# A change to a kernel

A Trainium2 kernel in raw Bass. Each change is traced through the code before it is run; then its result is given, and at the end why.

## The inputs

From the reference program:

~~~python
D_MODEL = 1024
BATCH = 1
SEQ = 512
DEPTH = 2
POOL_GROUPS = 4
POOL_WINDOWS = (2, 4, 8, 16)
POOL_WIDTH = 3 * D_MODEL // 8
POOL_GROUP_DIM = POOL_WIDTH // POOL_GROUPS
CONV_WIDTH = 3 * D_MODEL // 8
HEAD_DIM = 64
DIL_CONFIGS = ((128, 1), (512, 4), (2048, 16))
HEADS_PER_GROUP = 4
ATTN_HEADS = HEADS_PER_GROUP * len(DIL_CONFIGS)
ATTN_WIDTH = ATTN_HEADS * HEAD_DIM
ATTN_OUT_WIDTH = HEADS_PER_GROUP * HEAD_DIM
ROT_DIM = HEAD_DIM // 4
ROPE_THETA = 500000.0
QUERY_BLOCK = 128
N_BRANCHES = 3
IN_SPLITS = (POOL_WIDTH, CONV_WIDTH, CONV_WIDTH, CONV_WIDTH, ATTN_WIDTH, ATTN_WIDTH, ATTN_WIDTH, N_BRANCHES * D_MODEL)
IN_WIDTH = POOL_WIDTH + 3 * CONV_WIDTH + 3 * ATTN_WIDTH + N_BRANCHES * D_MODEL
MEM_LEN = 256
MEM_HEADS = 4
MEM_HEAD_DIM = D_MODEL // 8
MEM_WIDTH = MEM_HEADS * MEM_HEAD_DIM
D_FF = ((8 * D_MODEL // 3 + 127) // 128) * 128
CONV_K = 3
RMS_EPS = 1e-6
GRID_W = 64
CTX_LEN = 256
ROPE_THETA_2 = 10000.0
ROPE_FREQS = HEAD_DIM // 4
A_HEADS = 8
def setup_inputs(seed=0):
    out = dict(first_inputs(seed))
    for name, value in second_inputs(seed + 1).items():
        if name != "x":
            out[name + "_2"] = value
    return out
def setup_inputs(seed=0):
    import zlib
    import numpy as np
    out = dict(_drawn_inputs(seed))
    spreads = {}
    factors = {'b_mod_2': 2.853,
     'norm_g_2': 4.641,
     'qk_norm_a_2': 8.0,
     'diff_lambda_2': 5.485,
     'diff_subln_2': 8.0,
     'sink_c_2': 8.0,
     'rpb_d_2': 8.0}
    for name, (base, spread) in spreads.items():
        noise = np.random.default_rng([zlib.crc32(name.encode()), seed]).standard_normal(out[name].shape)
        drawn = base * np.exp(spread * noise) if base else spread * noise
        out[name] = __import__('jax').numpy.asarray(drawn.astype(out[name].dtype))
    for name, factor in factors.items():
        out[name] = (out[name] * factor).astype(out[name].dtype)
    return out
~~~

## The kernel

This version passes the check below. Parts that the changes do not touch are left out, as marked.

~~~python
from contextlib import ExitStack, contextmanager
import concourse.bass as bass
from concourse import mybir
ALU = mybir.AluOpType
ACT = mybir.ActivationFunctionType
AX = mybir.AxisListType
F32 = mybir.dt.float32
F32R = mybir.dt.float32r
I32 = mybir.dt.int32
P = 128
DEPTH = 2
D = 1024
KB = D // P
T = 512
TC = 256
TA = T + TC
HD = 64
EPS = 1e-6
POOL = 3
HEADS = 4
# ... lines 21 to 34 left out
MODS = 6 * KB
MOD_UNITS = DEPTH * MODS
# ... lines 37 to 43 left out
TURN_PARTS = (6.28125, 0.0019350051879882812, 3.0199159819e-07)
MAGIC = 1.5 * 2 ** 23
# ... lines 46 to 51 stand in the diff
    def __init__(self, *names):
        self.n = {name: 0 for name in names}
        self.var = {name: 0 for name in names}
    def at(self, name, more=0):
        return self.n[name] + more + self.var[name]
    def add(self, name, k=1):
        self.n[name] += k
    @contextmanager
    def loop(self, eng, count, **per):
        n0, v0 = dict(self.n), dict(self.var)
        with eng.Fori(0, count) as i:
            for name, k in per.items():
                self.var[name] = i * k + self.var[name]
            yield i
        for name in self.n:
            moved = self.n[name] - n0[name]
            assert moved == per.get(name, 0), (name, moved, per)
            self.n[name] = n0[name] + count * moved
            self.var[name] = v0[name]
def build(nc, stream, modw, crow, x, mem, params1, positions, consts, poolw, masks, ctx, params2, cvec, small2, rope2, band, rpb, out):
    with ExitStack() as stack:
        def sem(name):
            return stack.enter_context(nc.semaphore(name))
        top = [0]
        def place(name, shape, dt=F32, at=None):
            size = 1
            for s in shape[1:]:
                size *= s
            if at is None:
                at = top[0]
                top[0] += -(-size // 8) * 8
            return nc.alloc_sbuf_tensor_at(name, shape, dt, offset=base0 + 4 * at)
# ... lines 84 to 89 left out
        COL = place("COL", [P, 16])
# ... lines 91 to 94 left out
        MX = place("MX", [P, 8])
        MR = place("MR", [P, TC])
# ... lines 97 to 99 left out
        X = place("X", [P, KB, T])
        S0 = top[0]
        SCR_N = 4608
        top[0] += SCR_N
        SQ = place("SQ", [P, 2, TA], at=S0)
        ACC = place("ACC", [P, TA], at=S0 + 2 * TA)
        RS = place("RS", [P, TA], at=S0 + 3 * TA)
        TMP = place("TMP", [P, 2, TA], at=S0 + 4 * TA)
        Z = top[0]
# ... lines 109 to 111 left out
        ZU = Z + 2 * KB * T
# ... lines 113 to 128 left out
        PB = place("PB", [P, 2, TA], at=S0)
# ... lines 130 to 135 left out
        MEM = place("MEM", [P, KB, TC], at=ZU + 2 * KB * T)
# ... lines 137 to 152 left out
        at2 = [Z]
# ... lines 154 to 160 left out
        CTX = place2("CTX", [P, KB, TC])
        PAR2 = place2("PAR2", [P, 2 * KB * 4 + MOD_UNITS + 8 + P])
        NG = PAR2[:, 0:2 * KB * 4].rearrange("p (l g k) -> p l g k", l=DEPTH, g=4)
        BMOD = PAR2[:, 2 * KB * 4:2 * KB * 4 + MOD_UNITS]
        QKG = PAR2[:, 2 * KB * 4 + MOD_UNITS:2 * KB * 4 + MOD_UNITS + 8]
        HEAD_ONES = PAR2[:, 2 * KB * 4 + MOD_UNITS + 8:2 * KB * 4 + MOD_UNITS + 8 + P]
# ... lines 167 to 174 left out
        at_u2 = at2[0]
        U2 = place2("U2", [P, IN2, TA])
# ... lines 177 to 180 left out
        BIAS = place2("BIAS", [P, 2, BW])
        BAND = place2("BAND", [P, BW])
        ZERO = place2("ZERO", [P, TC])
# ... lines 184 to 188 left out
        Y2 = place("Y2", [P, KB, TA], at=at_u2 + 2 * KB * TA)
# ... lines 190 to 192 left out
        u4, tail = at_u2 + 4 * TA, at_u2 + IN2 * TA
        FIRST = dict(ptl=place("PTL_1", [P, 2, 6, 2, P], F32R, at=hi4), qh=place("QH_1", [P, TA], F32R, at=lo4),
                     ql=place("QL_1", [P, TA], F32R, at=lo4 + TA), kh=place("KH_1", [P, TA], F32R, at=lo4 + 2 * TA),
                     vh=place("VH_1", [P, TA], F32R, at=lo4 + 3 * TA), kl=place("KL_1", [P, TA], F32R, at=tail),
                     vl=place("VL_1", [P, TA], F32R, at=tail + TA))
        SECOND = dict(ptl=place("PTL_2", [P, 2, 6, 2, P], F32R, at=at_u2), qh=place("QH_2", [P, TA], F32R, at=u4),
# ... lines 199 to 212 stand in the diff
            return PS[:, b, 0:n]
        landed = [sem(f"landed{s}") for s in range(RAW_SLOTS)]
        raw_used = [sem(f"raw_used{s}") for s in range(RAW_SLOTS)]
        split_ready, units_done = sem("split_ready"), sem("units_done")
        taken = [sem("taken0"), sem("taken1")]
        consts_in, mem_in, pool_in, stored = sem("consts_in"), sem("mem_in"), sem("pool_in"), sem("stored")
        passed = sem("passed")
        tables_ready, sin_ready, ang_ready = sem("tables_ready"), sem("sin_ready"), sem("ang_ready")
        x_ready, sq_ready, sq_taken = sem("x_ready"), sem("sq_ready"), sem("sq_taken")
        stat_done, root_ready = sem("stat_done"), sem("root_ready")
# ... lines 223 to 226 left out
        pt_done, pts_ready, o_done, o_taken, ot_done = sem("pt_done"), sem("pts_ready"), sem("o_done"), sem("o_taken"), sem("ot_done")
        mem_ready, layer_ready = sem("mem_ready"), sem("layer_ready")
        merge_done = sem("merge_done")
        conv_ready, silu_ready = sem("conv_ready"), sem("silu_ready")
        rows_in, in2, bias_in, sv_ready = sem("rows_in"), sem("in2"), sem("bias_in"), sem("sv_ready")
        modw_in = [sem(f"modw_in{s}") for s in range(4)]
        crow_in, crow_ready, mod_used = sem("crow_in"), sem("crow_ready"), sem("mod_used")
        mod_done, mod_taken, lam_ready, y_ready = sem("mod_done"), sem("mod_taken"), sem("lam_ready"), sem("y_ready")
# ... lines 235 to 241 stand in the diff
        steps = 4 + 16 + 2
        uses = MIX_IN // 2 + 2 * KB + KB // 2 + KB // 2 + HEADS // 2 + HEADS // 2 + FF + KB // 2
        LAYER = {
            "pe": dict(units=UNITS_1, use0=uses, use1=uses, lo=3 * KB + 2 * POOL + 2 + KB + HEADS + FF, sqt=6 * (KB - 1), pool=16,
# ... lines 246 to 251 left out
        block = stack.enter_context(nc.Block())
# ... lines 253 to 256 left out
        def _(sp):
            sp.dma_start(X[:], x).then_inc(consts_in, 16)
            sp.dma_start(PAR[:], params1).then_inc(consts_in, 16)
            sp.dma_start(CV[:], cvec).then_inc(consts_in, 16)
            sp.dma_start(IDENT[:], consts[:, 0:P]).then_inc(consts_in, 16)
            sp.dma_start(ONES[:], consts[:, P:2 * P]).then_inc(consts_in, 16)
            sp.dma_start(COL[:], consts[:, 2 * P:2 * P + 16]).then_inc(consts_in, 16)
            sp.dma_start(INV16[:].rearrange("p a b -> p (a b)"), consts[:, 2 * P + 16:2 * P + 64]).then_inc(consts_in, 16)
# ... lines 265 to 271 stand in the diff
                for s in range(RAW_SLOTS):
                    sp.wait_ge(raw_used[s], i)
                    sp.dma_start(RAW[:, s:s + 1, :], stream[bass.ds(i * RAW_SLOTS + s, 1), :, :].rearrange("u p n -> p u n")).then_inc(landed[s], 16)
            sp.wait_ge(x_ready, DEPTH * 3 * KB + DEPTH * 2 * KB)
            sp.dma_start(out.rearrange("(k p) t -> p k t", p=P), X[:]).then_inc(stored, 16)
            sp.wait_ge(stored, 16)
# ... lines 278 to 301 left out
        def _(pe):
# ... lines 303 to 328 left out
            def statistics(n):
                m.add("sqt", KB - 1)
                pe.wait_ge(sq_taken, m.at("sqt"))
                for c0 in range(0, n, T):
                    c1 = min(c0 + T, n)
# ... lines 334 to 402 left out
                def values(n):
                    jj, r, rows = head(n)
                    for b in range(6):
                        g = max(b - 3, 0)
                        vb = b if b < 4 else r
                        v = U[:, C_V + 2 * g + jj, vb * P + rows.start:vb * P + rows.stop]
                        last = nc.tensor.matmul(PS[:, 6 + n % 2, 0:HD], PTS[:, n % 2, b * P:(b + 1) * P], v, start=b == 0, stop=b == 5)
                    last.then_inc(o_done, 1)
# ... lines 411 to 524 left out
            def heads(bufs, full, diff):
                nq = 6 if full else 4
                kh, kl, qh, ql, vh, vl, ptl = (bufs[n] for n in ("kh", "kl", "qh", "ql", "vh", "vl", "ptl"))
                m.add("qks")
                pe.wait_ge(qk_staged, m.at("qks"))
                def keys(qb):
                    return range(6) if qb < 4 else range(4, 6)
                def scores(n):
                    half, qb = (n % 2, n // 2) if diff else (n // nq, n % nq)
# ... lines 534 to 536 left out
                    for k0, k1 in ((0, T), (T, TA)) if qb < 4 else ((T, TA),):
                        for x, (lq, rk) in enumerate(((qh, kh), (qh, kl), (ql, kh))):
                            last = nc.tensor.matmul(FLAT[:, o:o + k1 - k0], lq[rows, q], rk[rows, k0:k1], start=x == 0, stop=x == 2)
                        o += k1 - k0
                    last.then_inc(s_done, 1)
                def transposed(src, qb):
# ... lines 543 to 563 stand in the diff
                scores(0)
                scores(1)
                if diff:
                    for qb in range(nq):
# ... lines 568 to 571 left out
                                scores(n + 2)
                        m.add("comb")
# ... lines 574 to 586 stand in the diff
                    last.then_inc(stat_done, 1)
                    return
                for n in range(2 * nq):
                    m.add("sc")
                    pe.wait_ge(scaled, m.at("sc"))
                    if n:
                        pe.wait_ge(ptl_ready, m.at("ptl"))
                    transposed(PB[:, n % 2, :], n % nq)
                    m.add("ptl")
                    if n + 2 < 2 * nq:
# ... lines 597 to 606 stand in the diff
                        m.add("vtr")
                        pe.wait_ge(vt_ready, m.at("vtr"))
# ... lines 609 to 613 left out
            for l in range(DEPTH):
# ... lines 615 to 618 left out
                chunk2(H2HI, H2LO, True, ready=True)
                chunk2(H2HI, H2LO, True)
# ... lines 621 to 632 stand in the diff
                    with m.loop(pe, 4, qks=1, sc=12, ptl=12, lo=6):
                        heads(FIRST, True, False)
                    m.add("qks")
                    pe.wait_ge(lo_ready, m.at("lo"))
                    pe.sem_inc(passed, 1)
# ... lines 638 to 669 left out
        def _(act):
# ... lines 671 to 687 left out
            def squares(src, n):
                for k in range(KB):
                    dst = square_slot(k)
# ... lines 691 to 709 stand in the diff
                A(dst, src, ACT.Copy).then_inc(hi_ready, 1)
            def norm_high(n=T):
                for k in range(KB):
                    high(HHI[:, k, :], TMP[:, k % 2, 0:n])
            def attention(count, kblocks, source, scale):
                n_keys = kblocks * P
# ... lines 716 to 721 left out
                for n in range(count):
# ... lines 723 to 726 left out
                    A(PTS[:, n % 2, 0:n_keys], FLAT[:, 4 * T:4 * T + n_keys], ACT.Copy).then_inc(pts_ready, 1)
            act.dma_start(MEM[:], mem).then_inc(mem_in, 16)
# ... lines 729 to 731 left out
            A(RT[:], SIN[:], ACT.Sin, scale=0.5).then_inc(sin_ready, 1)
            A(COS[:], SIN[:], ACT.Sin).then_inc(sin_ready, 1)
# ... lines 734 to 745 stand in the diff
                m.add("layer")
                act.wait_ge(layer_ready, m.at("layer"))
                act.dma_start(POOLW[:], poolw[bass.ds(m.at("layer", -1), 1), :, :, :].rearrange("l p b n -> p (l b) n")).then_inc(pool_in, 16)
# ... lines 749 to 795 left out
                for hh in range(HEADS):
                    m.add("otd")
                    act.wait_ge(ot_done, m.at("otd"))
                    A(OMHI[:, hh, :], bank(hh), ACT.Copy).then_inc(hi_ready, 1)
                def of_mo(k, dst, n):
                    if k % 2 == 0:
                        p = unit_wait()
# ... lines 803 to 809 stand in the diff
                squares(of_x, T)
                root(T)
# ... lines 812 to 825 left out
                def of_down(k, dst, n):
                    for u in range(k * MOD_CHUNK, (k + 1) * MOD_CHUNK):
                        if u >= 4:
                            act.wait_ge(mod_used, m.at("modu", u - 3))
                        act.dma_start(MODW[u % 4][:].unsqueeze(1), modw[bass.ds(m.at("layer", -1) * MOD_LAYER + u, 1), :, :].rearrange("u p n -> p u n")).then_inc(modw_in[u % 4], 16)
                    m.add("units", DOWN_UNITS)
# ... lines 832 to 841 stand in the diff
            act.dma_start(PAR2[:], params2).then_inc(in2, 16)
            act.dma_start(SM[:], small2.partition_broadcast(P)).then_inc(in2, 16)
            act.wait_ge(lam_ready, 1)
            A(LM[:, 2:4], LM[:, 0:2], ACT.Exp).then_inc(lam_ready, 1)
            def spans(full):
                return ((0, slice(0, T)), (1, slice(T, TA)))[:2 if full else 1]
            def squares_x(full, wait):
                for k in range(KB):
                    dst = square_slot(k)
                    if wait:
# ... lines 852 to 858 stand in the diff
                for k in range(KB):
                    m.add("val")
                    act.wait_ge(val_ready, m.at("val"))
# ... lines 862 to 874 left out
            def exps(n, n_keys, masked, sink):
# ... lines 876 to 879 left out
                src = PB[:, n % 2, 0:n_keys] if masked else FLAT[:, 2 * (n % 2) * T:2 * (n % 2) * T + n_keys]
                A(PB[:, n % 2, 0:n_keys], src, ACT.Exp, bias=MX[:, 2 + n % 2:3 + n % 2], scale=HD ** -0.5,
                  accum_out=DEN[:, n % 2:n % 2 + 1]).then_inc(exp_done, 1)
            def transposed_high(par, q, n_keys):
# ... lines 884 to 890 stand in the diff
                def scale(n):
                    m.add("r")
                    act.wait_ge(r_ready, m.at("r"))
                    A(PB[:, n % 2, 0:n_keys(n)], PB[:, n % 2, 0:n_keys(n)], ACT.Identity, scale=MX[:, 4 + n % 2:5 + n % 2]).then_inc(scaled, 1)
                def output(i):
                    m.add("o")
                    act.wait_ge(o_done, m.at("o"))
                    half, c = i // (nq // 2), i % (nq // 2) * 2 * P
                    rows = slice(half * HD, half * HD + HD)
                    A(H2HI[rows, block, c:c + 2 * P], PS[rows, 6 + i % 2:7 + i % 2, 0:2 * P], ACT.Copy).then_inc(hi_ready, 1)
                last = 2 * nq - 1
                exps(0, n_keys(0), masked, sink and sink(0))
                scale(0)
                for n in range(last + 1):
                    if n < last:
# ... lines 906 to 916 stand in the diff
                    return TA if qb < 4 else TC
                def output(i):
# ... lines 919 to 931 stand in the diff
                        for n in (2 * qb + 2, 2 * qb + 3):
# ... lines 933 to 945 stand in the diff
            def second_qk(j):
                return (SECOND["qh"], U2[:, bass.ds(j + 6, 1), :]), (SECOND["kh"], U2[:, bass.ds(j + 10, 1), :])
            def first_heads(full, masked, sink=None):
# ... lines 949 to 960 left out
            for l in range(DEPTH):
# ... lines 962 to 970 left out
                if l:
                    act.dma_start(BAND[:], band[:, 0:BW]).then_inc(in2, 16)
                    act.dma_start(CMASK[:], band[:, BW:BW + HD]).then_inc(in2, 16)
                with m.loop(act, IN2 // 2, units=2, use0=1, use1=1) as i:
# ... lines 975 to 991 stand in the diff
                    act.wait_ge(rows_in, 16)
# ... lines 993 to 1012 stand in the diff
                squares_x(full, True)
                root(n2)
                norm_high2(l, 3, full)
                with m.loop(act, QUARTERS, units=2 * KB, use0=KB, use1=KB, val=KB):
                    with m.loop(act, KB // 2, units=2, use0=1, use1=1, val=2) as i:
                        for p in range(2):
# ... lines 1019 to 1022 left out
                            act.wait_ge(val_ready, m.at("val"))
                            A(GHI[:, bass.ds(2 * i + p, 1), 0:n2], TMP[:, p:p + 1, 0:n2], ACT.Copy).then_inc(hi_ready, 1)
                    m.add("units", KB)
                    m.add("use0", KB // 2)
                    m.add("use1", KB // 2)
                def of_y3(k, dst, n):
# ... lines 1029 to 1035 stand in the diff
        def _(dve):
            m = Marks(*MARKS)
# ... lines 1038 to 1041 left out
            STT = nc.vector.scalar_tensor_tensor
            def par(c):
# ... lines 1044 to 1054 left out
            def sq_arrived(k):
                m.add("sq", 2 if k == 1 else 1)
                dve.wait_ge(sq_ready, m.at("sq"))
            def y_arrived(k):
                for j in ((0, 1) if k == 1 else (k,)):
                    m.add(f"use{j % 2}")
                for p in range(2) if k == 1 else (k % 2,):
                    dve.wait_ge(taken[p], m.at(f"use{p}", 1))
# ... lines 1063 to 1070 stand in the diff
                TT(dst, src, hi.bitcast(F32), ALU.subtract).then_inc(lo_ready, 1)
            def norm_apply(gain):
                for k in range(KB + 1):
                    if k < KB:
                        dve.drain()
                        STT(TMP[:, k % 2, 0:T], X[:, k, :], par(gain + k), RS[:, 0:T], ALU.mult, ALU.mult).then_inc(val_ready, 1)
# ... lines 1077 to 1126 left out
            dve.drain()
            for k in range(KB):
# ... lines 1129 to 1136 stand in the diff
            m.add("layer")
            with m.loop(dve, DEPTH, **LAYER["dve"]):
                nc.vector.tensor_copy(PL[:], PAR[:, bass.ds(m.at("layer", -1), 1), :]).then_inc(layer_ready, 1)
# ... lines 1140 to 1201 left out
                def maximum(n):
                    r = n // 2 % 4
                    c0 = 2 * (n % 2) * T
# ... lines 1205 to 1258 left out
                def maximum_m(n):
                    c0 = 2 * (n % 2) * T
# ... lines 1261 to 1314 left out
            for p in range(2):
                TTR(RT2[:, 0:HD], SM[:, 2 * p * HD:(2 * p + 1) * HD], SM[:, (2 * p + 1) * HD:(2 * p + 2) * HD], 1.0, 0.0, ALU.mult, ALU.add, LM[:, p:p + 1])
# ... lines 1317 to 1323 stand in the diff
            dve.drain()
            TS(LM[:, 4:5], LM[:, 4:5], -LAMBDA0, None, ALU.add)
            nc.vector.memset(DEN[:], 0.0).then_inc(mod_taken, 1)
# ... lines 1327 to 1390 left out
            def negative_max(n, n_keys, bias=None, sink=None):
                c0 = 2 * (n % 2) * T
# ... lines 1393 to 1407 left out
            def transposed_low(bufs, par, q, n_keys):
                m.add("pts")
                dve.wait_ge(pts_ready, m.at("pts"))
                b = n_keys // P
                TT(bufs["ptl"][:, par, 0:b, q, :], FLAT[:, 4 * T:4 * T + n_keys].rearrange("p (b n) -> p b n", n=P),
                   PTH[:, par, 0:b, q, :].bitcast(F32), ALU.subtract).then_inc(ptl_ready, 1)
            def heads(bufs, full, block, following, bias=None, sink=None, after_scores=None):
                nq = 6 if full else 4
                def n_keys(n):
                    return TA if n % nq < 4 else TC
                def maximum(n):
                    half, qb = n // nq, n % nq
                    negative_max(n, n_keys(n), bias and bias(half, qb), sink and sink(half))
                def inverse(n):
                    m.add("exp")
                    dve.wait_ge(exp_done, m.at("exp"))
                    d = DEN[:, n % 2:n % 2 + 1]
                    if sink is not None:
                        TT(d, d, ES[:, n % 2:n % 2 + 1], ALU.add)
                        dve.drain()
                    nc.vector.reciprocal(MX[:, 4 + n % 2:5 + n % 2], d).then_inc(r_ready, 1)
                def output(i):
                    m.add("hi")
                    dve.wait_ge(hi_ready, m.at("hi"))
                    half, c = i // (nq // 2), i % (nq // 2) * 2 * P
                    rows = slice(half * HD, half * HD + HD)
                    TT(H2LO[rows, block, c:c + 2 * P], PS[rows, 6 + i % 2:7 + i % 2, 0:2 * P], H2HI[rows, block, c:c + 2 * P].bitcast(F32),
                       ALU.subtract).then_inc(lo_ready, 1)
                last = 2 * nq - 1
                maximum(0)
                maximum(1)
                inverse(0)
                for n in range(last + 1):
                    if n < last:
                        inverse(n + 1)
                    if n == last - 1:
                        low_parts(following, "qkh", qk_high, qk_staged)
                    transposed_low(bufs, n // 2 % 2, n % 2, n_keys(n))
                    if n + 2 <= last:
# ... lines 1447 to 1454 stand in the diff
                def n_keys(qb):
                    return TA if qb < 4 else TC
                for n in range(2):
                    negative_max(n, TA)
                for qb in range(6):
# ... lines 1460 to 1463 left out
                    TS(MX[:, 5:6], MX[:, 5:6], LM[:, 4:5], None, ALU.mult).then_inc(r_ready, 1)
                    dve.drain()
                    if qb < 5:
# ... lines 1467 to 1483 stand in the diff
                TT(H2LO[:, block, :], OF[:].unsqueeze(1), H2HI[:, block, :].bitcast(F32), ALU.subtract).then_inc(lo_ready, 1)
                dve.drain()
            def second_qk(j):
                return ((SECOND["ql"], U2[:, bass.ds(j + 6, 1), :], SECOND["qh"]), (SECOND["kl"], U2[:, bass.ds(j + 10, 1), :], SECOND["kh"]))
# ... lines 1488 to 1494 left out
            for l in range(DEPTH):
# ... lines 1496 to 1509 left out
                for c in range(5) if l else range(6, 14):
                    m.n[f"use{c % 2}"] = use[c % 2] + c // 2 + 1
                    dve.wait_ge(taken[c % 2], m.at(f"use{c % 2}", 1))
                    turn(c)
                for p in range(2):
                    m.n[f"use{p}"] = use[p] + IN2 // 2
# ... lines 1516 to 1531 stand in the diff
                    with m.loop(dve, 4, qkh=1, s=12, exp=12, pts=12, hi=6) as j:
                        heads(FIRST, True, bass.ds(j, 1), first_q(j))
                    low_parts(second_qk(0), "qkh", qk_high, qk_staged)
                    m.add("sc", 4 * 12)
                    with m.loop(dve, 4, qkh=1, vh=1, s=12, exp=12, sc=6, pts=6, root=1, hi=1) as j:
                        second_v(j)
                        heads_diff(bass.ds(j + 4, 1), second_qk(j + 1))
# ... lines 1539 to 1544 stand in the diff
                            nc.vector.tensor_copy(SK[:, 2 + half:3 + half], SINK8[:, bass.ds(j + 4 * half, 1)])
                        dve.drain()
# ... lines 1547 to 1553 stand in the diff
                        dve.wait_ge(bias_in, m.at("bias"))
                        for h in range(2):
                            STT(BIAS[:, h, :].rearrange("p (d c) -> p d c", c=HD), BIAS[:, h, :].rearrange("p (d c) -> p d c", c=HD), HD ** 0.5,
                                CMASK[:].unsqueeze(1).to_broadcast([P, DR, HD]), ALU.mult, ALU.add)
# ... lines 1558 to 1563 stand in the diff
                root_inverse(n2)
                residual2(l, 2, full)
# ... lines 1566 to 1597 left out
def kernel(**inputs):
# ... lines 1599 to 1602 left out
    f4 = np.float32
# ... lines 1604 to 1641 left out
    par = np.stack([np.concatenate([columns(a[n][l]) for n in (
        "norm_mix_pre", "norm_mix_post", "norm_mem_pre", "norm_mem_post", "norm_memkv", "norm_ffn_pre", "norm_ffn_post",
        "pool_scale", "conv_b_w", "conv_ffn_w")], axis=1) for l in range(DEPTH)], axis=1)
    gq, gk = (np.tile(a["qk_norm_a_2"][0, i], 2)[:, None] for i in range(2))
    params2 = np.concatenate([columns(a["norm_g_2"]), columns(a["b_mod_2"]), gq, gk, columns(a["diff_subln_2"]), gq, gq, gq, gq, gk,
# ... lines 1647 to 1654 stand in the diff
        diag[:, g * gd:(g + 1) * gd, g * gd:(g + 1) * gd] = a["pool_w"][:, g]
    poolw = np.stack([diag[:, k * P:(k + 1) * P, c * P:(c + 1) * P] for c, k in (
# ... lines 1657 to 1714 left out
~~~

## The check

Each version is built for the chip and then run in the instruction-level simulator with its race detector on. The run must end, and the outputs must be finite and agree with the reference within bounds. A version can fail by a data race, a semaphore race, a deadlock, NaN or inf, wrong values, a read of memory that it has not written, or a refusal by the build. The simulator fills memory that was never written with NaN and refuses most reads of bytes that still belong to an earlier tile. The race detector takes semaphore waits and drains, with what follows from them, as order. Queue order serves between TensorE's matmuls and transposes, except in the row-tile case below; on another engine it does not order a compute instruction's write after an earlier compute instruction's read, whatever the distance. It also counts as data races, when nothing orders them, two engines on one PSUM bank and 32-partition quadrant, reads included; two matmuls from different row tiles of one tiling mode into one bank and quadrant; and two Pool instructions in which different Q7 cores both read or both write the same 16 partitions, the cores being counted from each operand's start partition. A wait on an engine's compute instruction covers its earlier compute instructions. Most reads of SBUF or PSUM bytes last written under another tensor's name are refused, padding included.

## Change 1, to the kernel above

~~~diff
--- before.py
+++ after.py
@@ -46,6 +46,7 @@
 PI_IN = 3.1415925
 DR = 14
 BW = DR * HD
+BIAS_HEADS = 2 * HEADS + 2
 RAW_SLOTS = 4
 SLOTS = 2
 class Marks:
@@ -199,14 +200,15 @@
                       ql=place("QL_2", [P, TA], F32R, at=u4 + TA), kh=place("KH_2", [P, TA], F32R, at=tail),
                       kl=place("KL_2", [P, TA], F32R, at=tail + TA), vh=place("VH_2", [P, TA], F32R, at=tail + 2 * TA),
                       vl=place("VL_2", [P, TA], F32R, at=at2[0] - TA))
-        COMB = place("COMB", [P, 2, TA], at=S0 + 4 * TA)
-        OF = place("OF", [P, TA], at=at_u2 + 2 * TA)
-        OSQ = place("OSQ", [P, TA], at=at_u2 + 3 * TA)
-        bias_rows = nc.dram_tensor("bias_rows", (2 * HEADS * (DR + 1), HD, 2 * HD - 1), F32).ap()
+        COMB = place("COMB", [P, TA], at=tail + 3 * TA)
+        OF = place("OF", [P, TA], at=tail + 4 * TA)
+        OSQ = place("OSQ", [P, TA], at=tail + 5 * TA)
+        assert tail + 6 * TA <= at2[0] - TA
+        bias_rows = nc.dram_tensor("bias_rows", (BIAS_HEADS * (DR + 1), HD, 2 * HD - 1), F32).ap()
         def skewed(half):
             row = HD * (2 * HD - 1)
             return bass.AP(tensor=bias_rows.tensor, offset=(1 - half) * row + HD - 1,
-                           ap=[[(DR + 1) * row, 2 * HEADS], [2 * HD - 2, HD], [row, DR], [1, HD]])
+                           ap=[[(DR + 1) * row, BIAS_HEADS], [2 * HD - 2, HD], [row, DR], [1, HD]])
         PS = stack.enter_context(nc.psum_tensor("PS", [P, 8, T], F32))
         FLAT = PS[:].rearrange("p b n -> p (b n)")
         def bank(b, n=T):
@@ -235,7 +237,7 @@
         relu_ready, ss_ready, root_row, hsq_ready = sem("relu_ready"), sem("ss_ready"), sem("root_row"), sem("hsq_ready")
         bias_used, sub_ready, root_sub = sem("bias_used"), sem("sub_ready"), sem("root_sub")
         qk_high, qk_staged, v_high, v_staged = sem("qk_high"), sem("qk_staged"), sem("v_high"), sem("v_staged")
-        of_taken = sem("of_taken")
+        of_taken, head_sum, head_normed, mr_ready = sem("of_taken"), sem("head_sum"), sem("head_normed"), sem("mr_ready")
         r_ready, scaled, combined, ptl_ready = sem("r_ready"), sem("scaled"), sem("combined"), sem("ptl_ready")
         MARKS = ("of", "qkh", "qks", "vh", "vs", "r", "sc", "comb", "ptl", "modw", "crow", "modu", "raw", "modd", "modt", "relu", "ss", "rr", "y", "hsq", "bias", "in2", "units", "use0", "use1", "consts", "mem", "pool", "x", "sq", "sqt", "stat", "root", "val", "hi", "lo", "pooled", "mixed",
                  "vt", "vtr", "roped", "s", "max", "exp", "pt", "pts", "o", "ot", "otk", "gate", "merge", "conv", "silu", "layer", "otd")
@@ -265,7 +267,7 @@
             sp.dma_start(MASK0[:], masks[:, 0:T + 3]).then_inc(consts_in, 16)
             sp.dma_start(MASK12[:], masks[:, T + 3:T + 3 + 2 * P]).then_inc(consts_in, 16)
             sp.dma_start(SIN[:].bitcast(I32), positions.partition_broadcast(P)).then_inc(consts_in, 16)
-            sp.dma_start(bias_rows, rpb.rearrange("h d w -> (h d) w").unsqueeze(1).to_broadcast([2 * HEADS * (DR + 1), HD, 2 * HD - 1])).then_inc(rows_in, 16)
+            sp.dma_start(bias_rows, rpb.rearrange("h d w -> (h d) w").unsqueeze(1).to_broadcast([BIAS_HEADS * (DR + 1), HD, 2 * HD - 1])).then_inc(rows_in, 16)
             for s in range(RAW_SLOTS):
                 sp.dma_start(RAW[:, s, :], stream[s, :, :]).then_inc(landed[s], 16)
             with sp.Fori(1, n_units // RAW_SLOTS) as i:
@@ -543,21 +545,25 @@
                     for b in range(len(keys(qb))):
                         last = nc.tensor.transpose(FLAT[:, 4 * T + b * P:4 * T + (b + 1) * P], src[:, b * P:(b + 1) * P], IDENT[:])
                     last.then_inc(pt_done, 1)
-                def values(i):
-                    par = 0 if diff else i % 2
-                    if diff:
+                def values(i, part):
+                    par = i % 2
+                    ks = keys(2 * i % nq)
+                    if part:
+                        pass
+                    elif diff:
                         m.add("of")
                         if i >= 2:
                             pe.wait_ge(of_taken, m.at("of", -2))
                     else:
                         m.add("lo")
                         pe.wait_ge(lo_ready, m.at("lo", -2))
-                    ks = keys(2 * i % nq)
-                    for b, kb in enumerate(ks):
+                    half = len(ks) // 2
+                    for b, kb in list(enumerate(ks))[part * half:(part + 1) * half]:
                         for x, (lv, rp) in enumerate(((vh, PTH), (vh, ptl), (vl, PTH))):
                             last = nc.tensor.matmul(PS[:, 6 + i % 2, 0:2 * P], lv[:, kb * P:(kb + 1) * P], rp[:, par, b, :, :].rearrange("p q n -> p (q n)"),
                                                     start=b == 0 and x == 0, stop=b == len(ks) - 1 and x == 2)
-                    last.then_inc(o_done, 1)
+                    if part:
+                        last.then_inc(o_done, 1)
                 def v_in():
                     m.add("vs")
                     pe.wait_ge(v_staged, m.at("vs"))
@@ -574,13 +580,15 @@
                         pe.wait_ge(combined, m.at("comb"))
                         if qb:
                             pe.wait_ge(ptl_ready, m.at("ptl"))
-                        transposed(COMB[:, qb % 2, :], qb)
+                        transposed(COMB, qb)
                         m.add("ptl")
-                        if qb == 1:
+                        if qb == 2:
                             v_in()
-                        if qb % 2:
-                            pe.wait_ge(ptl_ready, m.at("ptl"))
-                            values(qb // 2)
+                        if qb >= 2:
+                            values(qb // 2 - 1, qb % 2)
+                    pe.wait_ge(ptl_ready, m.at("ptl"))
+                    for part in range(2):
+                        values(nq // 2 - 1, part)
                     pe.wait_ge(of_taken, m.at("of"))
                     for c0, c1 in ((0, T), (T, TA)):
                         last = nc.tensor.matmul(FLAT[:, 4 * T + c0:4 * T + c1], ONES[:], OSQ[:, c0:c1], start=True, stop=True)
@@ -597,10 +605,11 @@
                         scores(n + 2)
                     if n == 2 and bufs is SECOND:
                         v_in()
-                    if n % 2 == 0 and n:
-                        values(n // 2 - 1)
+                    if n >= 2:
+                        values(n // 2 - 1, n % 2)
                 pe.wait_ge(ptl_ready, m.at("ptl"))
-                values(nq - 1)
+                for part in range(2):
+                    values(nq - 1, part)
             def v_to_tokens(chunks_):
                 for n, c in enumerate(chunks_):
                     if n:
@@ -621,12 +630,16 @@
                 chunks2(IN2 - 2, H2HI, H2LO, True)
                 sets_idle()
                 if l == 0:
-                    with m.loop(pe, 5, hsq=1):
+                    pe.wait_ge(mod_taken, m.at("modt", 1))
+                    for c in range(5):
                         m.add("hsq")
                         pe.wait_ge(hsq_ready, m.at("hsq"))
+                        if c >= 2:
+                            pe.wait_ge(root_row, c - 1)
                         for c0, c1 in ((0, T), (T, TA)):
-                            last = nc.tensor.matmul(FLAT[:, 6 * T + c0:6 * T + c1], HEAD_ONES, SQ[:, 0, c0:c1], start=True, stop=True)
-                        last.then_inc(stat_done, 1)
+                            o = (4 + c % 2 * 2) * T
+                            last = nc.tensor.matmul(FLAT[:, o + c0:o + c1], HEAD_ONES, SQ[:, c % 2, c0:c1], start=True, stop=True)
+                        last.then_inc(head_sum, 1)
                     v_to_tokens([5] + list(range(14, 18)))
                     m.add("vs")
                     pe.wait_ge(v_staged, m.at("vs"))
@@ -691,19 +704,23 @@
                     src(k, dst, n)
                 first[0] = False
                 m.add("sqt", KB - 1)
-            def root(n):
+            def inverse_root(dst, src):
+                A(dst, src, ACT.Ln, bias=COL[:, 0:1])
+                act.drain()
+                return A(dst, dst, ACT.Exp, scale=-0.5)
+            def root(n, dst=None, src=None):
                 m.add("stat")
                 act.wait_ge(stat_done, m.at("stat"))
-                A(RS[:, 0:n], FLAT[:, 6 * T:6 * T + n], ACT.Sqrt, bias=COL[:, 0:1], scale=1.0 / D).then_inc(root_ready, 1)
+                inverse_root(RS[:, 0:n] if dst is None else dst, FLAT[:, 6 * T:6 * T + n] if src is None else src).then_inc(root_ready, 1)
             def of_y(k, dst, n):
                 p = unit_wait()
                 m.add(f"use{p}")
                 A(Y[:, k, :], bank(3 * p), ACT.Copy)
-                A(dst[:, 0:n], bank(3 * p), ACT.Square).then_inc(taken[p], 1)
+                A(dst[:, 0:n], bank(3 * p), ACT.Square, scale=D ** -0.5).then_inc(taken[p], 1)
             def of_x(k, dst, n):
                 m.add("x")
                 act.wait_ge(x_ready, m.at("x"))
-                A(dst[:, 0:n], X[:, k, :], ACT.Square).then_inc(sq_ready, 1)
+                A(dst[:, 0:n], X[:, k, :], ACT.Square, scale=D ** -0.5).then_inc(sq_ready, 1)
             def high(dst, src, sem_=None):
                 m.add("val")
                 act.wait_ge(val_ready, m.at("val"))
@@ -734,12 +751,13 @@
             act.wait_ge(mem_in, 16)
             act.wait_ge(tables_ready, 1)
             def of_mem(k, dst, n):
-                A(dst[:, 0:n], MEM[:, k, :], ACT.Square).then_inc(sq_ready, 1)
+                A(dst[:, 0:n], MEM[:, k, :], ACT.Square, scale=D ** -0.5).then_inc(sq_ready, 1)
             squares(of_mem, TC)
             root(TC)
             def of_x0(k, dst, n):
-                A(dst[:, 0:n], X[:, k, :], ACT.Square).then_inc(sq_ready, 1)
+                A(dst[:, 0:n], X[:, k, :], ACT.Square, scale=D ** -0.5).then_inc(sq_ready, 1)
             squares(of_x0, T)
+            act.wait_ge(mr_ready, 1)
             root(T)
             m.add("mem", 16)
             with m.loop(act, DEPTH, **LAYER["act"]):
@@ -803,7 +821,7 @@
                         m.add(f"use{p}")
                     p = (m.n["units"] - 1) % SLOTS
                     A(Y[:, k, :], bank(3 * p + k % 2), ACT.Copy)
-                    sq = A(dst[:, 0:n], bank(3 * p + k % 2), ACT.Square)
+                    sq = A(dst[:, 0:n], bank(3 * p + k % 2), ACT.Square, scale=D ** -0.5)
                     sq.then_inc(taken[p] if k % 2 else sq_ready, 1)
                 squares(of_mo, T)
                 root(T)
@@ -832,10 +850,10 @@
                     act.wait_ge(units_done, m.at("units"))
                     m.add(f"use{k % 2}")
                     A(Y[:, k, :], bank(3 * (k % 2)), ACT.Copy)
-                    A(dst[:, 0:n], bank(3 * (k % 2)), ACT.Square).then_inc(taken[k % 2], 1)
+                    A(dst[:, 0:n], bank(3 * (k % 2)), ACT.Square, scale=D ** -0.5).then_inc(taken[k % 2], 1)
                 squares(of_down, T)
+                root(T)
                 m.add("modu", MOD_LAYER)
-                root(T)
                 squares(of_x, T)
                 root(T)
             act.dma_start(CTX[:], ctx).then_inc(in2, 16)
@@ -852,7 +870,7 @@
                         m.add("x")
                         act.wait_ge(x_ready, m.at("x"))
                     for v, c in spans(full):
-                        last = A(dst[:, c], (CTX if v else X)[:, k, :], ACT.Square)
+                        last = A(dst[:, c], (CTX if v else X)[:, k, :], ACT.Square, scale=D ** -0.5)
                     last.then_inc(sq_ready, 1)
                 m.add("sqt", KB - 1)
             def norm_high2(l, part, full):
@@ -884,7 +902,14 @@
                 m.add("pt")
                 act.wait_ge(pt_done, m.at("pt"))
                 A(PTH[:, par, 0:n_keys // P, q, :], FLAT[:, 4 * T:4 * T + n_keys].rearrange("p (b n) -> p b n", n=P), ACT.Copy).then_inc(pts_ready, 1)
-            def heads(full, masked, block, following, sink=None):
+            def load_bias(j):
+                act.wait_ge(bias_used, m.at("bias", 1))
+                m.add("bias")
+                for h in range(2):
+                    for half in range(2):
+                        act.dma_start(BIAS[half * HD:(half + 1) * HD, h, :].rearrange("p (d c) -> p d c", c=HD),
+                                      skewed(half)[bass.ds(2 * j + h, 1), :, :, :].rearrange("h q d c -> (h q) d c")).then_inc(bias_in, 16)
+            def heads(full, masked, block, following, sink=None, biased=None):
                 nq = 6 if full else 4
                 def n_keys(n):
                     return TA if n % nq < 4 else TC
@@ -906,11 +931,14 @@
                         exps(n + 1, n_keys(n + 1), masked, sink and sink((n + 1) // nq))
                     if n == last - 1:
                         high_parts(following, qk_high)
+                        if biased is not None:
+                            load_bias(biased)
                     transposed_high(n // 2 % 2, n % 2, n_keys(n))
                     if n < last:
                         scale(n + 1)
-                    if n % 2 and n >= 3:
-                        output((n - 3) // 2)
+                    if n % 2 == 0 and n >= 4:
+                        output(n // 2 - 2)
+                output(nq - 2)
                 output(nq - 1)
             def heads_diff(block, following):
                 def n_keys(qb):
@@ -919,13 +947,13 @@
                     m.add("o")
                     act.wait_ge(o_done, m.at("o"))
                     A(OF[:, 2 * i * P:2 * (i + 1) * P], PS[:, 6 + i % 2, 0:2 * P], ACT.Copy)
-                    A(OSQ[:, 2 * i * P:2 * (i + 1) * P], PS[:, 6 + i % 2, 0:2 * P], ACT.Square).then_inc(of_taken, 1)
+                    A(OSQ[:, 2 * i * P:2 * (i + 1) * P], PS[:, 6 + i % 2, 0:2 * P], ACT.Square, scale=P ** -0.5).then_inc(of_taken, 1)
                 for n in range(2):
                     exps(n, TA, False, None)
                 for qb in range(6):
                     m.add("r")
                     act.wait_ge(r_ready, m.at("r"))
-                    A(COMB[:, qb % 2, 0:n_keys(qb)], PB[:, 0, 0:n_keys(qb)], ACT.Identity, scale=MX[:, 4:5]).then_inc(scaled, 1)
+                    A(COMB[:, 0:n_keys(qb)], PB[:, 0, 0:n_keys(qb)], ACT.Identity, scale=MX[:, 4:5]).then_inc(scaled, 1)
                     m.add("comb")
                     if qb < 5:
                         act.wait_ge(combined, m.at("comb"))
@@ -933,13 +961,12 @@
                             exps(n, n_keys(qb + 1), False, None)
                     if qb == 4:
                         high_parts(following, qk_high)
-                    if qb % 2 == 0 and qb:
-                        output(qb // 2 - 1)
-                    transposed_high(0, qb % 2, n_keys(qb))
+                    if qb == 4:
+                        output(0)
+                    transposed_high(qb // 2 % 2, qb % 2, n_keys(qb))
+                output(1)
                 output(2)
-                m.add("stat")
-                act.wait_ge(stat_done, m.at("stat"))
-                A(OSQ[:], FLAT[:, 4 * T:4 * T + TA], ACT.Sqrt, bias=COL[:, 0:1], scale=1.0 / P).then_inc(root_ready, 1)
+                root(TA, OSQ[:], FLAT[:, 4 * T:4 * T + TA])
                 m.add("val")
                 act.wait_ge(val_ready, m.at("val"))
                 A(H2HI[:, block, :], OF[:].unsqueeze(1), ACT.Copy).then_inc(hi_ready, 1)
@@ -975,17 +1002,20 @@
                     take2(U2[:, bass.ds(2 * i, 1), :], True)
                     take2(U2[:, bass.ds(2 * i + 1, 1), :], True)
                 if l == 0:
-                    with m.loop(act, 5, stat=1, rr=1) as c:
-                        act.wait_ge(root_row, m.at("rr", 1))
-                        m.add("rr")
-                        A(SQ[:, 0:1, :], U2[:, bass.ds(c, 1), :], ACT.Square).then_inc(hsq_ready, 1)
-                        m.add("stat")
-                        act.wait_ge(stat_done, m.at("stat"))
-                        A(RS[:], FLAT[:, 6 * T:6 * T + TA], ACT.Sqrt, bias=COL[:, 0:1], scale=1.0 / HD).then_inc(root_ready, 1)
+                    def head_root(c):
+                        act.wait_ge(head_sum, c + 1)
+                        if c >= 2:
+                            act.wait_ge(head_normed, c - 1)
+                        inverse_root(TMP[:, c % 2, :], FLAT[:, (4 + c % 2 * 2) * T:(4 + c % 2 * 2) * T + TA]).then_inc(root_row, 1)
+                    for c in range(5):
+                        A(SQ[:, c % 2, :], U2[:, c, :], ACT.Square, scale=HD ** -0.5).then_inc(hsq_ready, 1)
+                        if c:
+                            head_root(c - 1)
+                    head_root(4)
                     v_to_tokens([5] + list(range(14, 18)))
                     first_heads(True, False)
                     high_parts(second_qk(0), qk_high)
-                    with m.loop(act, 4, max=12, r=6, comb=6, pt=6, o=3, stat=1, val=1) as j:
+                    with m.loop(act, 4, max=12, r=6, comb=6, pt=6, o=3, val=1, stat=1) as j:
                         high_parts(((SECOND["vh"], U2[:, bass.ds(j + 14, 1), :]),), v_high)
                         heads_diff(bass.ds(j + 4, 1), second_qk(j + 1))
                 else:
@@ -993,20 +1023,17 @@
                     v_to_tokens([5] + list(range(14, 18)))
                     first_heads(False, True, lambda half: SK[:, half:half + 1])
                     high_parts(second_qk(0), qk_high)
+                    for h in range(2):
+                        for half in range(2):
+                            act.dma_start(BIAS[half * HD:(half + 1) * HD, h, :].rearrange("p (d c) -> p d c", c=HD), skewed(half)[h]).then_inc(bias_in, 16)
                     with m.loop(act, 4, max=8, r=8, pt=8, o=4, bias=1) as j:
-                        act.wait_ge(bias_used, m.at("bias", 1))
-                        m.add("bias")
-                        for h in range(2):
-                            for half in range(2):
-                                act.dma_start(BIAS[half * HD:(half + 1) * HD, h, :].rearrange("p (d c) -> p d c", c=HD),
-                                              skewed(half)[bass.ds(2 * j + h, 1), :, :, :].rearrange("h q d c -> (h q) d c")).then_inc(bias_in, 16)
                         high_parts(((SECOND["vh"], U2[:, bass.ds(j + 14, 1), :]),), v_high)
-                        heads(False, True, bass.ds(j + 4, 1), second_qk(j + 1))
+                        heads(False, True, bass.ds(j + 4, 1), second_qk(j + 1), biased=j + 1)
                 def of_y2(k, dst, n):
                     p = unit_wait()
                     m.add(f"use{p}")
                     A(Y2[:, k, 0:n], FLAT[:, 3 * p * T:3 * p * T + n], ACT.Copy)
-                    A(dst[:, 0:n], FLAT[:, 3 * p * T:3 * p * T + n], ACT.Square).then_inc(taken[p], 1)
+                    A(dst[:, 0:n], FLAT[:, 3 * p * T:3 * p * T + n], ACT.Square, scale=D ** -0.5).then_inc(taken[p], 1)
                 n2 = TA if full else T
                 squares(of_y2, n2)
                 root(n2)
@@ -1029,7 +1056,7 @@
                     if k == 0:
                         m.add("y", 1)
                         act.wait_ge(y_ready, m.at("y"))
-                    A(dst[:, 0:n], Y2[:, k, 0:n], ACT.Square).then_inc(sq_ready, 1)
+                    A(dst[:, 0:n], Y2[:, k, 0:n], ACT.Square, scale=D ** -0.5).then_inc(sq_ready, 1)
                 squares(of_y3, n2)
                 root(n2)
         @block.vector
@@ -1063,8 +1090,7 @@
             def root_inverse(n):
                 m.add("root")
                 dve.wait_ge(root_ready, m.at("root"))
-                nc.vector.reciprocal(RS[:, 0:n], RS[:, 0:n])
-                dve.drain()
+                dve.sem_inc(passed, 1)
             def low(dst, src, hi):
                 m.add("hi")
                 dve.wait_ge(hi_ready, m.at("hi"))
@@ -1129,8 +1155,7 @@
                 add_squares(k, TC, sq_arrived)
             m.add("root")
             dve.wait_ge(root_ready, m.at("root"))
-            nc.vector.reciprocal(MR[:], RS[:, 0:TC])
-            dve.drain()
+            nc.vector.tensor_copy(MR[:], RS[:, 0:TC]).then_inc(mr_ready, 1)
             for k in range(KB):
                 add_squares(k, T, sq_arrived)
             root_inverse(T)
@@ -1317,7 +1342,6 @@
                 dve.drain()
             TS(SINK8[:], SM[:, 4 * HD:4 * HD + 8], HD ** 0.5, None, ALU.mult)
             TS(QKG[:, 2:3], QKG[:, 2:3], 1.0 - LAMBDA0, None, ALU.mult)
-            nc.vector.memset(ZERO[:], 0.0)
             dve.drain().then_inc(lam_ready, 1)
             dve.wait_ge(lam_ready, 2)
             TT(LM[:, 4:5], LM[:, 3:4], LM[:, 2:3], ALU.subtract)
@@ -1447,8 +1471,9 @@
                         maximum(n + 2)
                         if n + 2 == last and after_scores is not None:
                             dve.drain().then_inc(after_scores, 1)
-                    if n % 2 and n >= 3:
-                        output((n - 3) // 2)
+                    if n % 2 == 0 and n >= 4:
+                        output(n // 2 - 2)
+                output(nq - 2)
                 output(nq - 1)
                 dve.drain()
             def heads_diff(block, following):
@@ -1467,17 +1492,15 @@
                         negative_max(2 * qb + 2, n_keys(qb + 1))
                     m.add("sc")
                     dve.wait_ge(scaled, m.at("sc"))
-                    c = COMB[:, qb % 2, 0:n_keys(qb)]
+                    c = COMB[:, 0:n_keys(qb)]
                     STT(c, PB[:, 1, 0:n_keys(qb)], MX[:, 5:6], c, ALU.mult, ALU.add).then_inc(combined, 1)
                     if qb < 5:
                         negative_max(2 * qb + 3, n_keys(qb + 1))
                     else:
                         low_parts(following, "qkh", qk_high, qk_staged)
-                    transposed_low(SECOND, 0, qb % 2, n_keys(qb))
+                    transposed_low(SECOND, qb // 2 % 2, qb % 2, n_keys(qb))
                 m.add("root")
                 dve.wait_ge(root_ready, m.at("root"))
-                nc.vector.reciprocal(OSQ[:], OSQ[:])
-                dve.drain()
                 STT(OF[:], OF[:], QKG[:, 2:3], OSQ[:], ALU.mult, ALU.mult).then_inc(val_ready, 1)
                 m.add("hi")
                 dve.wait_ge(hi_ready, m.at("hi"))
@@ -1516,16 +1539,10 @@
                     dve.wait_ge(taken[p], m.at(f"use{p}", 1))
                 m.add("units", IN2)
                 if l == 0:
-                    nc.vector.memset(MX[:, 6:7], 0.0).then_inc(root_row, 1)
-                    with m.loop(dve, 5, root=1) as c:
-                        m.add("root")
-                        dve.wait_ge(root_ready, m.at("root"))
-                        nc.vector.reciprocal(RS[:], RS[:])
+                    for c in range(5):
+                        dve.wait_ge(root_row, c + 1)
+                        STT(U2[:, c, :], U2[:, c, :], QKG[:, 3 + c:4 + c], TMP[:, c % 2, :], ALU.mult, ALU.mult).then_inc(head_normed, 1)
                         dve.drain()
-                        STT(U2[:, bass.ds(c, 1), :], U2[:, bass.ds(c, 1), :], PAR2[:, bass.ds(c + (2 * KB * 4 + MOD_UNITS + 3), 1)],
-                            RS[:].unsqueeze(1), ALU.mult, ALU.mult).then_inc(root_row, 1)
-                        dve.drain()
-                    for c in range(5):
                         turn(c)
                     dve.drain().then_inc(roped, 1)
                     first_qkv()
@@ -1539,6 +1556,7 @@
                 else:
                     dve.drain().then_inc(roped, 1)
                     first_qkv()
+                    nc.vector.memset(ZERO[:], 0.0)
                     with m.loop(dve, 4, qkh=1, s=8, exp=8, pts=8, hi=4) as j:
                         for half in range(2):
                             nc.vector.tensor_copy(SK[:, half:half + 1], SM[:, bass.ds(j + (4 * HD + 4 * half), 1)])
@@ -1547,7 +1565,6 @@
                         heads(FIRST, False, bass.ds(j, 1), first_q(j), lambda half, qb: BAND[:, (3 - qb) * P:(3 - qb) * P + T],
                               lambda half: SK[:, 2 + half:3 + half])
                     low_parts(second_qk(0), "qkh", qk_high, qk_staged)
-                    nc.vector.memset(MX[:, 6:7], 0.0).then_inc(bias_used, 1)
                     with m.loop(dve, 4, qkh=1, vh=1, s=8, exp=8, pts=8, hi=4, bias=64) as j:
                         second_v(j)
                         m.add("bias", 64)
@@ -1558,6 +1575,8 @@
                         dve.drain()
                         heads(SECOND, False, bass.ds(j + 4, 1), second_qk(j + 1),
                               lambda half, qb: BIAS[:, half, (6 - 2 * qb) * HD:(6 - 2 * qb) * HD + T], after_scores=bias_used)
+                    m.add("bias", 64)
+                    dve.wait_ge(bias_in, m.at("bias"))
                 m.add("units", KB)
                 for k in range(KB):
                     add_squares(k, n2, y_arrived)
@@ -1647,8 +1666,8 @@
                               np.kron(np.eye(2), np.ones((HD, HD))).astype(f4)], axis=1)
     small2 = np.concatenate([a["diff_lambda_2"][0].ravel(), a["sink_c_2"][0]])
     w = 2 * HD - 1
-    rpb = np.zeros((2 * HEADS, DR + 1, w), f4)
-    rpb[:, :, 48:48 + 31] = a["rpb_d_2"][0]
+    rpb = np.zeros((BIAS_HEADS, DR + 1, w), f4)
+    rpb[:2 * HEADS, :, 48:48 + 31] = a["rpb_d_2"][0]
     gd = 3 * D // 8 // 4
     diag = np.zeros((DEPTH, POOL * P, POOL * P), f4)
     for g in range(4):
~~~

### Trace

1. Hunks in diff order.
- `BIAS_HEADS` = 10; `bias_rows`, `skewed`, its DMA and host `rpb` grow to it.
- COMB loses its double buffer. COMB, OF and OSQ move to tail+3TA..tail+6TA.
- New semaphores `head_sum`, `head_normed`, `mr_ready`.
- `values` is split in two parts; the diff path alternates `par`.
- The head RMS loop is double-buffered on SQ, TMP and banks 4/5 and 6/7.
- Sqrt plus DVE reciprocal becomes Ln, drain, Exp on ScalarE; Square carries `D ** -0.5`.
- Outputs come later. The BIAS load is prefetched, with a dummy fifth load and a final `bias_in` wait.
- The ZERO memset moves. The two `MX[:, 6:7]` memsets go.

2. Arithmetic of the roots. Square with scale D^-0.5 gives x²/D, so the ones-matmul gives the mean. `inverse_root` computes exp(-0.5·ln(mean+bias)), where the bias column previously served Sqrt at the same point. OSQ uses P^-0.5 and the heads HD^-0.5, matching the old divisors. Every printed source feeding `root` was changed. The in-place Exp follows `act.drain()`. Values agree.

3. Does a RS rewrite pass a DVE reader? The memory root is now read by `tensor_copy(MR[:], RS[:, 0:TC]).then_inc(mr_ready, 1)`, and ScalarE does `act.wait_ge(mr_ready, 1)` before the next root. `root_inverse` keeps its `root_ready` wait, and that chain (sq_taken, stat_done, root_ready) follows earlier DVE work, so the lost drain removes no needed order. Elsewhere ScalarE wrote RS with Sqrt at the same points.

4. COMB as one buffer. ScalarE writes it at qb=1 after `transposed_high` waited `pt_done` for qb=0, so TensorE has read it; that transpose itself waited `combined`. DVE writes after `scaled`. First, middle and last trips are alike. Closed.

5. PTH/PTL in the diff path, parity qb//2%2. TensorE at qb=2 waits `ptl_ready` 2, then runs values(0,0); qb=3 runs values(0,1) and increments `o_done`; qb=4 and 5 run values(1); after the loop, `ptl` 6 and values(2). Parity 0 is rewritten at qb=4, after `output(0)` waited `o_done`. values(2) goes to bank 6 after `of_taken` 1. keys(4) has two blocks, half=1, so start and stop each occur once. `v_in` at qb=2 precedes the first values. The second PTL_2 parity reaches at_u2+4TA, exactly where OF and OSQ have left.

6. Other heads. At n=4 the parity-0 rewrite waits `pt_done` of n=4, issued after values(0,1) at n=3; a wait on a TensorE instruction covers the earlier ones. Output(0) comes at n=4, and values(2,0) at n=6 needs that `lo`; it has been given. At n=11, values(4,1); then values(5) needs output(3), issued at n=10. No cycle. Output counts stay 6 and 4.

7. New homes. Y2 spans at_u2+16TA to +24TA, that is tail-2TA to tail+6TA, so nothing long-lived was in the new range. COMB, OF and OSQ serve only l=0. All three are filled under their own names: COMB over n_keys, OF and OSQ by 3×256 columns. BIAS and BAND are loaded in l=1, ordered by the residual between layers. ZERO is memset in l=1 before the drained SK copies and its masked use.

8. Prefetched BIAS. The initial four DMAs give 64. DVE waits 64(j+1). `load_bias` at n=6 waits `bias_used` j+1, issued with a drain after maximum(7) at n=5. The last load, j+1=4, reads heads 8 and 9; the largest offset is 149·8128+8064, below 150·8128. Host rows there are zero. `rows_in` is awaited first.

9. Can the dummy load meet Y2 writes? BIAS follows U2, so it lies at tail or later; Y2 chunks 0 and 1 end at tail. Chunk 2 first takes a square slot, whose reuse depends on `sq_taken` from `add_squares`, and DVE runs that after `dve.wait_ge(bias_in, m.at("bias"))`, now 320. The body of `square_slot` is left out, but two SQ slots and KB-1 `sqt` fit this. It closes by that chain.

10. The head RMS loop. TensorE at c=2 waits `root_row` 1, ScalarE's read of c=0; at c=4, 3. Square(2) into SQ slot 0 follows head_root(0), which waited `head_sum` 1. TMP reuse at c=2 waits `head_normed` 1; at c=4, 3. DVE rewrites U2[c] after `root_row` c+1, hence after the Square. QKG columns 3..7 lie inside its width 8. Old SQ and TMP readers are behind ScalarE through stat_done and the projection units.

11. Banks 4/5 are new there. `hsq_ready` follows ScalarE's takes, and `mod_taken` covers DVE's modulation reads; the memset of DEN supplies the extra count. The modulation counts are left out.

12. What follows? TensorE goes to `v_to_tokens` while ScalarE may still read banks 4/5 for c=4. Its PSUM target is left out. The `turn` scratch is left out too; DVE may turn chunks 6..13 while ScalarE now writes SQ and TMP, since the initial `root_row` wait went. Neither shows a failure in the printed lines.

13. Weighing: counts, parities and aliases close. The riskiest visible access is the dummy BIAS load over Y2, closed by the final `bias_in` wait ahead of `add_squares`. A race around step 12 stays possible. The forecast is a pass.

Verdict before the run: it passes the check (chance of passing: 66 in 100).

### Result

The version passed the check.

## Why change 1 passed

A near version failed with a data race:

~~~text
PsumBankConflict: PSUM bank conflict (core 0): PE WRITE(PS) and the earlier DVE READ(PS) both use PSUM bank 5, partitions 0-31, and nothing orders them: the earlier instruction is DVE instruction #1599 and engine PE is only synchronized with DVE instructions through #1598.
Prior Instruction I-9005 : DVE TensorTensor wait:S[mod_done]>=2 out=[dt.float32@MOD_61_set+176:[[192, 128], [1, 16]]] in=[dt.float32@PS_set+2560:[[4096, 128], [1, 16]], dt.float32@PAR2_110_set+152:[[296, 128], [1, 8], [0, 2]]] op=AluOpType.add  update:S[mod_taken]++1
[cut]
~~~

From that version to this one:

~~~diff
--- before.py
+++ after.py
@@ -631,4 +631,5 @@
                 sets_idle()
                 if l == 0:
+                    pe.wait_ge(mod_taken, m.at("modt", 1))
                     for c in range(5):
                         m.add("hsq")
@@ -1090,4 +1091,5 @@
                 m.add("root")
                 dve.wait_ge(root_ready, m.at("root"))
+                dve.sem_inc(passed, 1)
             def low(dst, src, hi):
                 m.add("hi")
~~~

The likeliest place to break was the head sum's move in PSUM. The old loop wrote `FLAT[:, 6 * T + c0:6 * T + c1]`, so it stayed off banks 4 and 5. The new one writes at `o = (4 + c % 2 * 2) * T`, so trips 0, 2 and 4 use banks 4 and 5.

The near version lacked `pe.wait_ge(mod_taken, m.at("modt", 1))`. Its message names a PE write of bank 5 and the earlier DVE instruction #1599, I-9005, reading `PS_set+2560`. With 512 words a bank, 2560 is the start of bank 5. PE was synchronized only through #1598. The message does not print the PE instruction, so the first head-sum matmul into bank 5 is only likely the other party. I-9005 itself ends with `update:S[mod_taken]++1`, so a wait on that count covers the read.

The deciding rule is that two engines on one bank and quadrant need an order, reads included. The check and message apply it, and the Trainium skill's page on PSUM says such pairs raise a hardware error when they access it at once. `hsq_ready` orders PE after ScalarE and what ScalarE had waited for, which did not cover this DVE read. The modulation code that sets the mark's value is left out; the pass confirms it suffices in the simulator.

No run shows `dve.sem_inc(passed, 1)` to matter on its own.

The trace in hindsight. The forecast was right. Step 11 decided it: it picked out banks 4 and 5 as new and closed them with `mod_taken`, the line whose absence the near version's run punished. It admitted that the modulation counts are left out; the pass settles that doubt for the simulator. Step 12 rested on left-out lines, the target of `v_to_tokens` and the scratch of `turn`; the pass settles both likewise. Step 9 relied on the unseen `square_slot`. Step 13 ranked the dummy BIAS load as riskiest, while the near run's fault lay at the head sum's banks. Recounts hold: 320 for the last `bias_in`, 149·8128+8064 below 150·8128, outputs 6 and 4.

To carry over. When a matmul loop is moved to other PSUM banks for double buffering, find the last reader of each newly used bank on every other engine and the wait that covers that read; a wait on the operand's producer need not cover it.
